# A change to a kernel

A Trainium2 kernel in Tile. Each change is traced through the code before it is run; then its result is given, and at the end why.

## The inputs

From the reference program:

~~~python
D_MODEL = 1024
BATCH = 1
SEQ = 512
DEPTH = 1
HEAD_DIM = 64
MOBA_HEADS = 8
NSA_HEADS = 8
NSA_GROUPS = 2
NSA_HPG = NSA_HEADS // NSA_GROUPS
N_HEADS_TOTAL = MOBA_HEADS + NSA_HEADS
MOBA_WIDTH = MOBA_HEADS * HEAD_DIM
NSA_WIDTH = NSA_HEADS * HEAD_DIM
NSA_KV_WIDTH = NSA_GROUPS * HEAD_DIM
MOBA_BLOCK = 256
MOBA_TOPK = 3
CMP_LEN = 32
CMP_STRIDE = 16
CMP_HIDDEN = 256
SEL_BLOCK = 64
SEL_TOPN = 16
WINDOW = 512
NUM_BUCKETS = 32
MAX_DISTANCE = 1024
Q_CHUNK = 64
EPS = 1e-6
NEG = -1e30
BIG = 1e30
SPLIT_SIZES = (MOBA_WIDTH, MOBA_WIDTH, MOBA_WIDTH, MOBA_WIDTH, NSA_WIDTH, NSA_KV_WIDTH, NSA_KV_WIDTH, NSA_KV_WIDTH, NSA_KV_WIDTH, NSA_KV_WIDTH, NSA_KV_WIDTH, 3 * NSA_HEADS, NSA_WIDTH, 2 * D_MODEL)
IN_WIDTH = sum(SPLIT_SIZES)
kernel_name = 'hybrid_moba_nsa_gated_block'
_drawn_inputs = setup_inputs
def setup_inputs(seed: int = 0) -> dict:
    key = jax.random.key(seed)
    ks = jax.random.split(key, 19)
    def normal(k, shape, s):
        return jax.random.normal(k, shape, jnp.float32) * s
    def gain(k, shape):
        return 1.0 + 0.1 * jax.random.normal(k, shape, jnp.float32)
    L = DEPTH
    flat = CMP_LEN * HEAD_DIM
    return {
        'x': normal(ks[0], (BATCH, SEQ, D_MODEL), 1.0),
        'norm_w': gain(ks[1], (L, D_MODEL)),
        'w_in': normal(ks[2], (L, D_MODEL, IN_WIDTH), D_MODEL ** -0.5),
        'q_norm_a': gain(ks[3], (L, HEAD_DIM)),
        'k_norm_a': gain(ks[4], (L, HEAD_DIM)),
        'q_norm_b': gain(ks[5], (L, HEAD_DIM)),
        'k_norm_cmp': gain(ks[6], (L, HEAD_DIM)),
        'k_norm_sel': gain(ks[7], (L, HEAD_DIM)),
        'k_norm_win': gain(ks[8], (L, HEAD_DIM)),
        'cmp_pos_k': normal(ks[9], (L, CMP_LEN, HEAD_DIM), 0.1),
        'cmp_w1_k': normal(ks[10], (L, flat, CMP_HIDDEN), flat ** -0.5),
        'cmp_w2_k': normal(ks[11], (L, CMP_HIDDEN, HEAD_DIM), CMP_HIDDEN ** -0.5),
        'cmp_pos_v': normal(ks[12], (L, CMP_LEN, HEAD_DIM), 0.1),
        'cmp_w1_v': normal(ks[13], (L, flat, CMP_HIDDEN), flat ** -0.5),
        'cmp_w2_v': normal(ks[14], (L, CMP_HIDDEN, HEAD_DIM), CMP_HIDDEN ** -0.5),
        'rel_bias': normal(ks[15], (NUM_BUCKETS, N_HEADS_TOTAL), 0.5),
        'w_branch_a': normal(ks[16], (L, MOBA_WIDTH, D_MODEL), MOBA_WIDTH ** -0.5),
        'w_branch_b': normal(ks[17], (L, NSA_WIDTH, D_MODEL), NSA_WIDTH ** -0.5),
        'w_out': normal(ks[18], (L, D_MODEL, D_MODEL), D_MODEL ** -0.5),
    }
def setup_inputs(seed=0):
    import zlib
    import numpy as np
    out = dict(_drawn_inputs(seed))
    spreads = {}
    factors = {'norm_w': 3.103,
     'q_norm_a': 8.0,
     'k_norm_a': 8.0,
     'q_norm_b': 8.0,
     'k_norm_cmp': 8.0,
     'k_norm_sel': 8.0,
     'k_norm_win': 8.0,
     'cmp_pos_k': 8.0,
     'cmp_pos_v': 7.002}
    for name, (base, spread) in spreads.items():
        noise = np.random.default_rng([zlib.crc32(name.encode()), seed]).standard_normal(out[name].shape)
        drawn = base * np.exp(spread * noise) if base else spread * noise
        out[name] = jnp.asarray(drawn.astype(out[name].dtype))
    for name, factor in factors.items():
        out[name] = (out[name] * factor).astype(out[name].dtype)
    return out
~~~

## The kernel

This version passes the check below. Parts that the changes do not touch are left out, as marked.

~~~python
import heapq
import itertools
from collections import deque
from contextlib import ExitStack
import numpy as np
import concourse.bass as bass
import concourse.tile as tile
from concourse import mybir
from concourse._compat import with_exitstack
F32 = mybir.dt.float32
F32R = mybir.dt.float32r
AF = mybir.ActivationFunctionType
ALU = mybir.AluOpType
AX = mybir.AxisListType
S = 512
D = 1024
DH = 64
P = 128
NT = S // P
KT = D // P
NEG = -1e30
EPS = 1e-6
TW = 640
NG = 16
C32 = 32
CMPH = 256
COFF, NCST = {}, 0
for _n, _w in (("ident", P), ("ii", DH), ("cmask", NT * C32), ("rowv", NT), ("hmask", 2), ("pos", 32), ("w2", 256)):
    COFF[_n] = (NCST, _w)
    NCST += _w
POFF = [0, 128, 384, 768]
WT = 560
NATT = 39
NW = 8
NRAW = 6
WGATES = False
WOUT = True
SCRATCH = 2048
NWARM = 44
LAT = 60
SHARE_A = 1.0
SHARE_F = 1.1
SHARE_C = 1.0
LAG = 20000
XR = 6000.0
MARGIN = 300
XQ = 1200
QA, KA_, VA, ZA, QB, KC, VC, KSL, VSL, KWN, VWN, GB, ZB, GM = (
    0, 512, 1024, 1536, 2048, 2560, 2688, 2816, 2944, 3072, 3200, 3328, 3352, 3864)
def tok_pieces():
    r = lambda a, n: list(range(a, a + n))
    d = {f"qk{p}": r(QA + 128 * p, 128) + r(KA_ + 128 * p, 128) for p in range(4)}
    d.update({f"v{i}": r(VA + 256 * i, 256) for i in range(2)})
    d.update({f"qb{i}": r(QB + 256 * i, 256) for i in range(2)})
    d["kb"] = r(KSL, 128) + r(KWN, 128) + r(GB, 24)
    d["vb"] = r(VSL, 128) + r(VWN, 128)
    return d
def chan_pieces():
    out = {"kc": KC, "vc": VC}
    for j in range(4):
        out[f"za{j}"] = ZA + 128 * j
        out[f"zb{j}"] = ZB + 128 * j
    for j in range(16):
        out[f"gm{j}"] = GM + 128 * j
    return out
def tok_layout():
    lay, n = {}, 0
    for name, cols in tok_pieces().items():
        lay[name] = (n, KT // 2, len(cols))
        n += KT // 2
    return lay, n
@with_exitstack
def hybrid_kernel(ctx: ExitStack, tc: tile.TileContext, x, x0, xT, wtok, wchan, gains, w1,
                  relone, wbr, wout, consts, out):
    nc = tc.nc
    cp = ctx.enter_context(tc.tile_pool(name="cp", bufs=1))
    wp = ctx.enter_context(tc.tile_pool(name="wp", bufs=NW))
    pg = ctx.enter_context(tc.tile_pool(name="pg", bufs=2, space=bass.MemoryType.PSUM))
    pss = ctx.enter_context(tc.tile_pool(name="pss", bufs=2, space=bass.MemoryType.PSUM))
    pst = ctx.enter_context(tc.tile_pool(name="pst", bufs=3, space=bass.MemoryType.PSUM))
    pso = ctx.enter_context(tc.tile_pool(name="pso", bufs=1, space=bass.MemoryType.PSUM))
    drp = ctx.enter_context(tc.tile_pool(name="drp", bufs=1, space=bass.MemoryType.DRAM))
    ET = mybir.EngineType
    ctx.enter_context(tc.manual_schedule(engines={ET.PE, ET.DVE, ET.Activation, ET.Pool, ET.SP}))
    uid = [0]
    def nm(s):
        uid[0] += 1
        return f"{s}{uid[0]}"
    now = [0.0]
    heap, seq = [], itertools.count()
    free = {"A": 1900.0, "D": 0.0, "P": 800.0, "Q": 400.0}
    OUT = {"A": 105, "D": 85, "P": 30}
    done, marked = {}, {}
    ap_ = ctx.enter_context(tc.tile_pool(name="att", bufs=NATT))
    sp = ctx.enter_context(tc.tile_pool(name="sp", bufs=2))
    RES = {"g": (pg, 2), "s": (pss, 2), "t": (pst, 3), "o": (pso, 1), "sb": (sp, 3), "gmt": (sp, 3), "nraw": (sp, 4),
           "ph": (sp, 3), "P": (sp, 2), "p0": (sp, 2), "T": (sp, 2), "pf": (sp, 2)}
    held = {k: [] for k in RES}
    waiters = {k: [] for k in RES}
    owner, keep = {}, []
    ENG = {"A": nc.scalar, "D": nc.vector, "d": nc.vector, "P": nc.gpsimd, "p": nc.gpsimd}
    lock = {"d": 0.0, "P": 0.0}
    def ca(n):
        return 93 + 0.834 * n
    def cap(n):
        return 51 + 0.834 * n
    def cd(n):
        return 65 + 1.045 * n
    def cg(n):
        return 180 + 2.08 * n
    def cm(n):
        return 4.5 + 0.4427 * n
    def either(n):
        return {"d": cd(n), "P": cg(n)}
    def ends(k, t, n):
        t = max(t, free[k.upper()])
        if k in lock:
            o = lock["d" if k == "P" else "P"]
            return max(t + n, o + n - 55 if o > t else 0.0)
        return (max(t, lock["d"]) if k == "p" else t) + n
    class Chain:
        def __init__(c, t=None, held=False):
            c.t = now[0] if t is None else t
            c.q = deque()
            c.held = held
        def start(c, t):
            c.t, c.held = t, False
            if c.q:
                c.push()
        def push(c):
            heapq.heappush(heap, (c.t, next(seq), c))
        def do(c, cost, fn, frees=None, slot=None):
            c.q.append((cost, fn, frees, slot))
            if len(c.q) == 1 and not c.held:
                c.push()
            return c
        def mark(c, *names):
            def f():
                for n in names:
                    done[n] = c.t
                    for fn in marked.pop(n, ()):
                        fn()
            return c.do(None, f)
        @staticmethod
        def after_mark(name, fn):
            if name in done:
                fn()
            else:
                marked.setdefault(name, []).append(fn)
        def call(c, fn):
            return c.do(None, fn)
        def step(c):
            cost, fn, frees, slot = c.q[0]
            if slot:
                t = room(slot)()
                if t is None:
                    waiters[slot].append(c)
                    return
                if t > c.t:
# ... lines 160 to 164 left out
            else:
                end, k = min((ends(k, c.t, n), k) for k, n in cost.items())
                if k in lock:
                    lock[k] = end
# ... lines 169 to 176 left out
        def ready(c):
            return None if c.q or c.held else c.t
    def dma(dst, src, n, t=None):
        nc.sync.dma_start(out=dst, in_=src)
        free["Q"] = max(free["Q"], (now[0] if t is None else t) + 1000) + max(450, n * P / 360)
        return free["Q"] + 1000
    def run_until(t):
        now[0] = max(now[0], t)
        while heap and heap[0][0] <= now[0]:
            heapq.heappop(heap)[2].step()
    def alloc(tag, name, shape=(P, 512), dt=F32):
        pool, n = RES[tag]
        t = pool.tile(list(shape), dt, name=nm(name), tag=tag, bufs=n)
        keep.append(t)
        h = held[tag]
        if len(h) >= n:
            h.remove(min((z for z in h if z[0] is not None), key=lambda z: z[0]))
        owner[id(t)] = o = [None, tag]
        h.append(o)
        return t
    def psum(tag, name, dt=F32):
        return alloc(tag, name, dt=dt)
    def release(t, when=None):
        o = owner[id(t)]
        o[0] = now[0] if when is None else when
        for c in waiters[o[1]]:
            c.t = max(c.t, o[0])
            c.push()
        waiters[o[1]].clear()
    def room(*tags):
        def f():
            r = 0.0
            for tag in tags:
                if len(held[tag]) >= RES[tag][1]:
                    t = [z[0] for z in held[tag] if z[0] is not None]
                    if not t:
                        return None
                    r = max(r, min(t))
            return r
        return f
    def need(*names):
        def f():
            t = [done.get(n) for n in names]
            return None if None in t else max(t)
        return f
    def all_of(*chains):
        def f():
            t = [c.ready() for c in chains]
            return None if None in t else max(t)
        return f
    class Group:
        def __init__(g, raws, outs):
            g.raws, g.outs = raws, outs
            g.uses = {}
            for o in outs:
                for z in (o,) if isinstance(o, int) else o[1:3]:
                    g.uses[z] = g.uses.get(z, 0) + 1
    class Stream:
        def __init__(w, entries, bufs, hi, lo):
            w.bufs, w.mk_hi, w.mk_lo = bufs, hi, lo
            w.raws, w.outs = [], []
            for e in entries:
# ... lines 239 to 242 left out
                else:
                    w.raws.append(e)
                    w.outs.append((None, 0, r0, o0))
            w.raw, w.out, w.chain, w.i, w.loaded, w.freed = {}, {}, {}, 0, 0, 0
            w.left, w.sums = {}, {}
        def load(w):
            i = w.loaded
            if i < len(w.raws) and i - w.freed < w.bufs:
                src, n = w.raws[i]
                t = wp.tile([P, WT], F32, name=nm("wr"), tag="wraw", bufs=NRAW)[:, :n]
                w.raw[i] = t, dma(t, src, 4 * n)
                w.loaded += 1
        def used(w, r, when=None):
            if r in w.sums:
                w.sums[r][2] -= 1
                if not w.sums[r][2]:
                    release(w.sums[r][0], when)
                return
            w.left[r] -= 1
            if not w.left[r]:
                w.freed += 1
                while w.loaded < len(w.raws) and w.loaded - w.freed < w.bufs:
                    w.load()
        def halves(w, c, i, n, raw, src):
            hi, lo = w.mk_hi()[:, :n], w.mk_lo()[:, :n]
            w.out[i] = hi, lo
            def f(e):
                if e is nc.scalar:
                    e.copy(hi, raw())
                else:
                    e.tensor_scalar(hi, raw(), 1.0, 1.0, op0=ALU.mult, op1=ALU.mult)
            c.do({"A": ca(n), "P": 78 + n}, f).mark((w, 0, i))
            c.do(either(n), lambda e: e.tensor_sub(lo, raw(), hi.bitcast(F32))).mark((w, 1, i))
            c.call(lambda: w.used(src, c.t))
        def split(w, upto):
            while len(w.chain) < min(upto, len(w.outs)):
                i = len(w.chain)
                g, k, r0, o0 = w.outs[i]
                o = 0 if g is None else g.outs[k]
                n = w.raws[r0][1]
                rs = [r0 + z for z in ((o,) if isinstance(o, int) else o[1:3]) if isinstance(z, int)]
                while w.loaded <= max(rs, default=-1):
                    assert w.loaded - w.freed < NRAW
                    w.load()
                for r in rs:
                    z = r - r0
                    w.left.setdefault(r, 1 if g is None else g.uses[z])
                if isinstance(o, int):
                    c = w.chain[i] = Chain(max(now[0], w.raw[r0 + o][1]))
                    w.halves(c, i, n, lambda t=w.raw[r0 + o][0]: t, r0 + o)
                    continue
                op, xa, xb, me, tag = o
                key = (o0, me)
                st = w.sums[key] = [None, [], g.uses.get(me, 0) + 1, None]
                c = w.chain[i] = Chain(held=True)
                ready = [max(now[0], *(w.raw[r][1] for r in rs))]
                wait = [w.sums[o0, z] for z in (xa, xb) if not isinstance(z, int)]
                get = lambda z, r0=r0, o0=o0: (w.raw[r0 + z][0] if isinstance(z, int) else w.sums[o0, z][0])
                idx = lambda z, r0=r0, o0=o0: r0 + z if isinstance(z, int) else (o0, z)
                def go(c=c, ready=ready, wait=wait):
                    if all(z[3] is not None for z in wait):
                        c.start(max(now[0], *ready, *(z[3] for z in wait)))
                def f(e, st=st, op=op, a=get(xa) if isinstance(xa, int) else xa, b=get(xb) if isinstance(xb, int) else xb,
                      get=get, tag=tag, n=n):
                    a, b = (z if not isinstance(z, str) else get(z) for z in (a, b))
                    st[0] = alloc(tag, "ws")
                    (e.tensor_add if op == "+" else e.tensor_sub)(st[0][:, :n], a, b)
                def after(c=c, st=st, xa=xa, xb=xb, idx=idx):
                    st[3] = c.t
                    for z in (xa, xb):
                        w.used(idx(z), c.t)
                    for fn in st[1]:
                        fn()
# ... lines 316 to 318 left out
                for z in pend:
                    z[1].append(go)
                if not pend:
                    go()
        def take(w, n, width):
            w.split(w.i + n)
            r = []
            for i in range(w.i, w.i + n):
                hi, lo = w.out.pop(i)
                r += [(hi[:, k:k + width], lo[:, k:k + width], w.chain[i])
                      for k in range(0, hi.shape[-1], width)]
            w.i += n
            return r
    def mm3(dst, sts, mvs, rows=1, start=True, stop=True, again=False):
        n = len(sts)
        cost = cm(dst.shape[-1]) * rows
        for k in range(0, n, rows):
            ks = range(k, k + rows)
            cs = {id(z[2]): z[2] for i in ks for z in (sts[i], mvs[i]) if z[2]}.values()
            if cs:
                yield all_of(*cs)
# ... lines 340 to 345 left out
    hh = cp.tile([P, KT, S], F32R, name="hh")
    hl = cp.tile([P, KT, S], F32R, name="hl")
    warm = cp.tile([P, 2], mybir.dt.bfloat16, name="warm")
    nc.gpsimd.memset(warm, 0.0)
    wcol = cp.tile([P, KT], F32, name="wcol")
    mhalf = cp.tile([P, 8], F32, name="mhalf")
    nc.gpsimd.memset(mhalf, -0.5)
    ones = cp.tile([P, 1], F32, name="ones")
    nc.gpsimd.memset(ones, 1.0)
    cst = cp.tile([P, NCST], F32, name="cst")
    gn = cp.tile([P, 6, DH], F32, name="gn")
    identr = cp.tile([P, P], F32R, name="identr")
    onesr = cp.tile([P, P], F32R, name="onesr")
    nc.vector.tensor_copy(onesr, ones.to_broadcast([P, P]))
    rx = cp.tile([P, NT], F32, name="rx")
    nrx = cp.tile([P, NT], F32, name="nrx")
    R = cp.tile([P, S], F32, name="R")
    nc.scalar.activation(R[:, :8], mhalf, AF.Exp)
    kcs = cp.tile([P, 2, 2, C32], F32R, name="kcs")
    gate = cp.tile([P, 24, NT], F32, name="gate")
    def cview(name):
        o, n = COFF[name]
        return cst[:, o:o + n]
# ... lines 369 to 375 left out
    def rsqrt_mean(c, dst, ss, n, w, parts=P):
        v = (lambda z: z() if callable(z) else z)
        c.do({"D": 70}, lambda e: e.tensor_scalar(v(ss), v(ss), 1.0 / n, EPS, op0=ALU.mult, op1=ALU.add))
        c.do({"p": 430 + 150 * w}, lambda e: e.tensor_tensor(v(dst), v(ss), mhalf[:parts, :w], op=ALU.pow))
    def att(name, dt=F32R):
        return ap_.tile([P, 512], dt, name=nm(name), tag="a")
# ... lines 382 to 385 left out
    def load_x(k):
        xat[k] = dma(xts[k], xT[(k - 1) * P:k * P, :], 2048)
    now[0] = 700.0
    xat[0] = dma(first[:, :S + KT], x0, 2080)
    pw = pg.tile([P, 512], F32, name="pw", tag="g")
    for _ in range(NWARM):
        nc.tensor.matmul(pw[:, :P], warm[:, :1].to_broadcast([P, P]), warm[:, :1].to_broadcast([P, P]), start=True,
                         stop=True)
    def x_split(k):
        w = w8[:, k:k + 1]
        c = Chain(xat[k])
        c.do({"A": 613}, lambda e: e.activation(hh[:, k, :], xts[k], AF.Copy, scale=w)).mark(f"xh{k}")
        c.do({"d": 666}, lambda e: e.scalar_tensor_tensor(hl[:, k, :], xts[k], w, hh[:, k, :].bitcast(F32),
                                                          op0=ALU.mult, op1=ALU.subtract),
             first if k == KT - 1 else None).mark(f"xl{k}")
    sq_sum = att("sq", F32)
    sums = Chain(0.0)
    def x_square(k):
        c, b = Chain(xat[k] + XQ), {}
        def f(e):
            b["t"] = alloc("gmt", "xsq") if k else sq_sum
            e.activation(b["t"], xts[k], AF.Square)
        def add():
            sums.do(None, lambda t=c.t: setattr(sums, "t", max(sums.t, t)))
            if k:
                sums.do(either(512), lambda e: e.tensor_add(sq_sum, sq_sum, b["t"]), lambda: b["t"])
            if k == KT - 1:
                sums.mark("sq")
        c.do({"A": ca(512)}, f, None, "gmt" if k else None).call(add)
    rx_todo = []
    def with_rx(fn):
        if "rx" in done:
            fn()
        else:
            rx_todo.append(fn)
    def x_rms():
        yield need("sq")
        yield room("o")
        ps = psum("o", "pss")
        for t in range(NT):
            nc.tensor.matmul(ps[:, t:t + 1], sq_sum[:, t * P:(t + 1) * P], ones, start=True, stop=True)
        yield 856
        c = Chain(now[0] + 230)
        c.do({"D": 70}, lambda e: e.tensor_scalar(rx, ps[:, :NT], 1.0 / D, EPS, op0=ALU.mult, op1=ALU.add), ps)
        c.do({"p": 1030}, lambda e: e.tensor_tensor(rx, rx, mhalf[:, :NT], op=ALU.pow))
        c.mark("rx").call(lambda: [fn() for fn in rx_todo])
        x_diag(c)
    def x_diag(c):
        c.call(lambda: setattr(c, "t", max(c.t, done["ident"])))
        c.do({"p": 160}, lambda e: e.tensor_scalar(nrx, rx, -1.0, 1.0, op0=ALU.mult, op1=ALU.mult))
        rh, rl = (cp.tile([P, NT], dt_, name=n_) for n_, dt_ in (("rxh", F32R), ("rxl", F32)))
# ... lines 437 to 446 left out
    def x_rows():
        yield need("dg")
        yield room("t")
        ps = psum("t", "prx")
        for i in range(2):
            nc.tensor.matmul(ps, onesr, dg[i], start=(i == 0), stop=(i == 1))
        yield cm(S) * 2
        Chain(now[0] + 230).do({"A": 478}, lambda e: e.copy(R, ps), ps).mark("R")
    tlay, _ = tok_layout()
    cnames = list(chan_pieces())
    def tok_tiles(name):
        i0, nt, n = tlay[name]
        return [(wtok[i0 + i][:, :2 * n], 2 * n) for i in range(nt)]
    def chan_tiles(name):
        return [(wchan[cnames.index(name), i], 512) for i in range(2)]
    ORDER_T = ("v0", "qk0", "qk1", "kc", "qk2", "vc", "v1", "qk3", "qb0", "kb", "vb", "za0", "za1", "qb1", "za2", "za3", "zb0", "zb1", "zb2", "zb3")
    tiles = []
# ... lines 464 to 491 left out
    W = Stream(tiles, NRAW - 1, lambda: wp.tile([P, WT], F32R, name=nm("wh"), tag="whi"),
               lambda: wp.tile([P, WT], F32R, name=nm("wl"), tag="wlo"))
    W1 = Stream([(w1[kv, q], 512) for kv in range(2) for q in range(8)], 1, lambda: att("vh"), lambda: att("vl"))
    def ahead(f):
        W.split(W.i + min(4, int(f * 4 + 0.8)))
# ... lines 497 to 526 left out
    def gemm_chan(name, emit):
        ws = W.take(2, P)
        yield need("R")
        yield room("g")
        ps = psum("g", "pgc")
        i = 0
        for c in mm3(ps, ws, [(hh[:, k, :], hl[:, k, :], None) for k in range(KT)]):
            yield c
            if not callable(c):
                i += 1
                ahead(i / KT / 2)
        emit(ps)
    def val(z):
        return z() if callable(z) else z
    def split(ch, dst, src, frees=None):
        ch.do({"A": ca(256)}, lambda e: e.copy(dst[:, :, 0, :], val(src)))
        ch.do(either(256), lambda e: e.tensor_sub(dst[:, :, 1, :], val(src), dst[:, :, 0, :].bitcast(F32)), frees)
    def norm_split(ch, dst, ps, t, g0):
        b = {}
        def f0(e):
            b["raw"] = alloc("nraw", "nraw", (P, 4, DH))
            b["xn"] = sp.tile([P, 4, DH], F32, name=nm("nxn"), tag="nxn", bufs=4)
            b["ss"] = sp.tile([P, 4], F32, name=nm("nss"), tag="nss", bufs=4)
            b["r"] = sp.tile([P, 4], F32, name=nm("nr"), tag="nr", bufs=4)
            e.activation(b["raw"], ps[:, :256].rearrange("p (h d) -> p h d", h=4), AF.Copy, scale=rx[:, t:t + 1])
        def f1(e):
            if g0 == 2:
                e.tensor_mul(b["xn"], b["xn"], gn[:, g0, :].unsqueeze(1).to_broadcast([P, 4, DH]))
            else:
                x4 = b["xn"].rearrange("p (a b) d -> p a b d", a=2)
                e.tensor_mul(x4, x4, gn[:, g0:g0 + 2, :].unsqueeze(2).to_broadcast([P, 2, 2, DH]))
# ... lines 558 to 564 left out
    def hl4(t):
        return t.rearrange("p (h s d) -> p h s d", s=2, d=DH)
    toks = {}
    def proj_norm(name, g0, tags="gggg"):
        toks[name] = [None] * NT
        def emit(t, ps):
            toks[name][t] = att(name)
            ch = Chain(now[0] + 230)
            if name == "kb":
                e_ = sp.tile([P, 24], F32, name=nm("ge"), tag="ge", bufs=4)
# ... lines 575 to 577 left out
                def g1(e):
                    e.tensor_scalar_add(e_, e_, 1.0)
                    e.reciprocal(gate[:, :, t], e_)
                ch.do({"D": 300}, g1)
            ch.mark(f"{name}.{t}")
        yield from gemm_tok(name, emit, tags)
    def proj_v(name, first=False):
        toks[name] = [None] * NT
        def emit(t, ps):
            toks[name][t] = att(name)
            ch = Chain(now[0] + 230)
            dst, src, r = hl4(toks[name][t]), ps[:, :256].rearrange("p (h d) -> p h d", d=DH), rx[:, t:t + 1]
            ch.do({"A": 358}, lambda e: e.activation(dst[:, :, 0, :], src, AF.Copy, scale=r))
            ch.do({"D": 396}, lambda e: e.scalar_tensor_tensor(
                dst[:, :, 1, :], src, r, dst[:, :, 0, :].bitcast(F32), op0=ALU.mult, op1=ALU.subtract), ps)
            ch.mark(f"{name}.{t}")
        yield from (gemm_first if first else gemm_tok)(name, emit)
    def toks_of(name):
        return need(*(f"{name}.{t}" for t in range(NT)))
    rtab = drp.tile([NG, 16, TW], F32, name="rtab")
# ... lines 598 to 609 left out
        def f():
            done["rtab"] = dma(rtab.rearrange("(two c) h v -> (c h) two v", two=2),
                               rt.unsqueeze(1).to_broadcast([P, 2, TW]), 5120)
            release(rt, now[0] + 2300)
        c.call(f)
    def load_bias(h):
        T = alloc("T", "T")
        row = rtab[0, h:h + 1, :]
        t = dma(T, bass.AP(tensor=row.tensor, offset=row.offset + P - 1,
                           ap=[[16 * TW - P // NG, NG], [-1, P // NG], [1, S]]), 2048)
        return T, t
    xws = {}
    def compress_w(kv):
        st = xws[kv] = []
        b = {}
        def emit(ps):
# ... lines 626 to 629 left out
                    def f(e, g=g, l=l, v=v):
                        if not g and not l:
                            b["X"] = alloc("gmt", "X", (P, 2, 256))
                        e.tensor_mul(b["X"][64 * l:64 * l + 64, g, :], v(ps), v(R))
                    ch.do({"D": 335}, f, ps if g and l else None, None if g or l else "gmt")
            for i8 in range(2):
                XW = att("XW", F32).rearrange("p (i g c) -> p i g c", g=2, c=C32)
# ... lines 637 to 649 left out
    def compress_h(kv):
# ... lines 651 to 664 left out
        hs = sp.tile([P, CMPH], F32, name=nm("hs"), tag="c1", bufs=1)
# ... lines 666 to 673 left out
        t1 = sp.tile([P, P], F32, name=nm("gt"), tag="c2")
# ... lines 675 to 680 left out
        G = t1
        if kv:
            yield room("gmt")
            G = alloc("gmt", "Gv", (P, 4, 4, C32))
# ... lines 685 to 688 left out
    def compress_k2(G):
# ... lines 690 to 694 left out
        kr = sp.tile([64, DH], F32, name="kr", tag="c4", bufs=1)
        sq = sp.tile([64, DH], F32, name="ksq", tag="c5", bufs=1)
        ss = sp.tile([64, 1], F32, name="kss", tag="nss", bufs=4)
        r = sp.tile([64, 1], F32, name="kr1", tag="nr", bufs=4)
        kh = sp.tile([64, 2, DH], F32, name="kh", tag="c6", bufs=1)
# ... lines 700 to 715 left out
    def compress_v2(G):
# ... lines 717 to 724 left out
        vr = sp.tile([P, 2, DH], F32, name="vr", tag="c8", bufs=1)
        vh = sp.tile([P, 2, 2, DH], F32R, name="vh", tag="c9", bufs=1)
# ... lines 727 to 736 left out
    def stack(srcs):
        pt = psum("t", "pq", F32R)
        for t in range(NT):
            nc.tensor.transpose(pt[:, t * P:(t + 1) * P], srcs[t], identr)
        return pt
    def heads(name, i):
        return [toks[name][t][:, i * P:(i + 1) * P] for t in range(NT)]
    def copy_on(e, dst, src):
        e.copy(dst, src) if e is nc.scalar else e.tensor_copy(dst, src)
    def q_stack(box, srcs):
        yield room("t")
        pt = stack(srcs)
        yield 4 * 85
        qs = att("qs")
        box.append((qs, Chain(now[0] + 230).do({"A": 478, "D": 600}, lambda e: copy_on(e, qs, pt.bitcast(F32)), pt)))
# ... lines 752 to 763 left out
                def f(e, dst=first[:, i, :], src=z[:, :P].bitcast(F32)):
                    if e is nc.scalar:
                        e.copy(dst, src)
                    else:
                        e.tensor_scalar(dst, src, 1.0, 1.0, op0=ALU.mult, op1=ALU.mult)
                c.do({"A": ca(P), "P": 78 + P}, f)
        box.append((ks, kx, c))
    class Unit:
        def __init__(u, q, ks, v, T, gate, first, last, before=None, after=None):
            u.q, u.ks, u.v, u.T, u.gate = q, ks, v, T, gate
            u.first, u.last, u.before, u.after = first, last, before, after
            u.c, u.p = {}, {}
            u.p0 = u.st = u.mate = u.both = None
        def stats(u):
            if u.st is None:
                u.st = sp.tile([P, 3, NT], F32, name=nm("sst"), tag="sst", bufs=4)
            return u.st
        def start(u):
            yield room("P")
            u.pb = alloc("P", "P", (P, 1280))
        def qk(u, b):
# ... lines 785 to 808 left out
            u.c[b] = u.soft(c, b, z)
        def bias(u, c, b, sps, frees, T, last=False):
            z, L, st = {}, P * (b + 1), u.stats()
            def f(e):
                z["sb"] = alloc("sb", "sb")
                e.tensor_tensor_reduce(z["sb"][:, :L], sps[:, :L], T[:, S - L:], scale=-1.0, scalar=3e38, op0=ALU.add,
                                       op1=ALU.min, accum_out=st[:, 0, b:b + 1])
                if last:
                    release(T, c.t)
            c.do({"D": cd(L)}, f, frees, "sb")
            return z
# ... lines 820 to 823 left out
            def f(e):
                if b == 0 and u.p0 is True:
                    u.p0 = alloc("p0", "p0", (P, P))
                e.activation(pv(), z["sb"][:, :L], AF.Exp, bias=st[:, 0, b:b + 1], scale=-1.0,
                             accum_out=st[:, 1, b:b + 1])
# ... lines 829 to 833 left out
        def tr(u, kb):
# ... lines 835 to 846 left out
            if kb < 3:
                def f(e):
                    z["t"] = alloc("ph", "ph", dt=F32R)
                    z["w"] = z["t"][:, :w], sp.tile([P, S], F32R, name=nm("pl"), tag="pl", bufs=3)[:, :w]
                    e.copy(z["w"][0], pt[:, :w])
# ... lines 852 to 854 left out
                def f(e):
                    z["t"] = alloc("pf", "pf", (P, P))
                    z["w"] = z["t"],
                    copy_on(e, z["t"], pt[:, :w])
# ... lines 859 to 879 left out
    O = [None]
# ... lines 881 to 891 left out
        def f(e):
            z["t"] = alloc("gmt", "ot", (DH, S))
            e.copy(z["t"], O[64:128, :])
        ch.do({"A": 478}, f, None, "gmt")
        def f(e):
            e.tensor_add(y[row:row + 64, :], O[0:64, :], z["t"])
            release(O, ch.t)
# ... lines 899 to 901 left out
    def y_try(k):
        if ("ys",) + k in done and ("zs",) + k in done:
            y, z, hi, lo = ys[k], zs[k], att("yh"), att("yl")
            ch = Chain(max(done[("ys",) + k], done[("zs",) + k]))
            ch.do(either(512), lambda e: e.tensor_mul(y, y, z))
            ch.do({"A": ca(512)}, lambda e: e.copy(hi, y))
            ch.do(either(512), lambda e: e.tensor_sub(lo, y, hi.bitcast(F32)))
            ch.mark(("y",) + k)
            yhl[k] = hi, lo, ch
    def moba_units():
        us = []
# ... lines 913 to 915 left out
            def pre(h=h, p=p, i=i, box=box):
                yield toks_of(f"qk{p}")
                yield toks_of(f"v{h // 4}")
                yield from q_stack(box["q"], heads(f"qk{p}", i))
                yield from k_stack(box["k"], heads(f"qk{p}", 2 + i))
                yield late
                yield need("rtab")
                yield room("T")
                box["T"] = load_bias(h)
# ... lines 925 to 928 left out
    def nsa_units(g):
        us = []
        box = {"q": [], "k": [], "c": []}
        def pre0():
# ... lines 933 to 956 left out
            m = sp.tile([P, 16], F32, name=nm("cm"), tag="cm")
            s3 = sc.rearrange("p i b c -> p (i b) c")
            bc = lambda z: z.unsqueeze(2).to_broadcast([P, 16, C32])
            den = sp.tile([P, 16], F32, name=nm("cd"), tag="cd")
# ... lines 961 to 970 left out
            def f(e):
                z["t"] = alloc("gmt", "pc", (P, NT, 4, C32))
                e.tensor_mul(z["t"].rearrange("p b i c -> p i b c"), sc, d4.unsqueeze(3).to_broadcast([P, 4, NT, C32]))
# ... lines 974 to 984 left out
        def pre1():
            yield box["pcc"].ready
            for j in range(2):
                yield room("t")
                pt = psum("t", "pct", F32R)
                for b in range(NT):
                    nc.tensor.transpose(pt[:, b * P:(b + 1) * P],
                                        box["pcs"][j][:, b].rearrange("p i s c -> p (i s c)"), identr)
                yield 4 * 85
                ch = att("ch")
                box["c"].append((ch, Chain(now[0] + 230).do({"A": 478, "D": 600}, lambda e, ch=ch, pt=pt: copy_on(
                    e, ch, pt.bitcast(F32)), pt)))
        for i in range(4):
            h = 4 * g + i
            for br in range(2):
                def before(o, i=i):
                    ch, c = box["c"][i // 2]
                    yield c.ready
                    nc.tensor.matmul(o, vz[g][:, i % 2, :], ch, start=False, stop=True)
                    yield cm(S)
                def pre(i=i, h=h, br=br):
                    if i == 0 and br == 0:
                        yield from pre0()
                    elif br == 0:
                        yield late
                        yield room("T")
                        box["T", i] = load_bias(8 + h)
                    if i == 0 and br == 1:
                        yield from pre1()
# ... lines 1014 to 1016 left out
                if br:
                    lead = us[-1][1]
                    lead.mate, u.p0 = u, True
                    lead.both = lambda: (box["both"], box["k"][1][2])
                us.append((pre, u))
        return us
    def late():
        return 0.0
    def attention():
        units = moba_units() + nsa_units(0) + nsa_units(1)
        pres = [p() for p, _ in units]
        yield from pres[0]
        yield from pres[1]
        prev = None
        def until_cost(g, n):
            if n in lates:
                return
            for v in g:
                if v is late:
                    lates.add(n)
                    return
                yield v
                if not callable(v):
                    return
        lates = set()
        for n in range(len(units) + 1):
            u = units[n][1] if n < len(units) else None
            nxt = pres[n + 2] if n + 2 < len(units) else iter(())
            if u:
                yield from u.start()
            for s in range(NT):
                if u:
                    yield from u.qk(NT - 1 - s)
                if prev:
                    yield from prev.tr(s)
                    if s > 1:
                        yield from prev.pv(s - 2)
                yield from until_cost(nxt, n)
            if prev:
                yield from prev.pv(2)
                yield from prev.pv(3)
            yield from nxt
            prev = u
        if WGATES:
            x_again()
    def zgate(m, j):
        z = zs[m, j] = att("zs", F32)
        def emit(ps):
            b = {}
            def f(e):
                b["t"] = alloc("gmt", "th")
                e.activation(b["t"], z, AF.Tanh, scale=0.5)
            ch = Chain(now[0] + 230).do({"D": 602}, lambda e: e.tensor_mul(z, ps, R), ps)
            ch.do({"A": ca(512)}, f, None, "gmt")
            ch.do({"d": 602}, lambda e: e.scalar_tensor_tensor(z, b["t"], 1.0, z, op0=ALU.add, op1=ALU.mult),
                  lambda: b["t"])
            ch.mark(("zs", m, j)).call(lambda: y_try((m, j)))
        yield from gemm_chan(f"z{m}{j}", emit)
    gms = {}
    def gmgate(w, j):
        t = att("gm", F32)
        def emit(ps):
            c = Chain(now[0] + 230).do({"D": 602}, lambda e: e.tensor_mul(t, ps, R), ps)
            gms[w, j] = t, c.do({"A": ca(512)}, lambda e: e.activation(t, t, AF.Tanh, scale=0.5))
        yield from gemm_chan(f"gm{8 * w + j}", emit)
    TX = {}
    def xrows(k):
        return xT[(k - 1) * P:k * P, :] if k else x0[:, :S]
    def x_again():
        for k in range(4):
            xs = []
            for i in range(2):
                t = att("xa", F32)
                c = Chain(dma(t, xrows(k + 4 * i), 2048))
                c.do({"A": 613}, lambda e, t=t, k=k, i=i: e.activation(t, t, AF.Copy, scale=wcol[:, k + 4 * i:k + 4 * i + 1]))
                xs.append((t, c))
            (x1, c1), (x2, c2) = xs
            ta, tb = att("ta", F32), att("tb", F32)
            ts = [(z, att("th"), att("tl")) for z in (ta, tb)]
            h = (slice(0, 256), slice(256, 512))
            c = Chain(held=True)
            c.do(either(256), lambda e, x1=x1, ta=ta: e.tensor_sub(ta[:, h[0]], x1[:, h[1]], x1[:, h[0]]))
            c.do(either(256), lambda e, x2=x2, ta=ta: e.tensor_sub(ta[:, h[1]], x2[:, h[1]], ta[:, h[0]]))
            c.do(either(256), lambda e, x1=x1, x2=x2, tb=tb: e.tensor_sub(tb[:, h[0]], x2[:, h[1]], x1[:, h[1]]))
            c.do(either(256), lambda e, x2=x2, ta=ta, tb=tb: e.tensor_sub(tb[:, h[1]], x2[:, h[0]], ta[:, h[1]]))
            for z, hi, lo in ts:
                c.do({"A": ca(512)}, lambda e, z=z, hi=hi: e.copy(hi, z))
                c.do(either(512), lambda e, z=z, hi=hi, lo=lo: e.tensor_sub(lo, z, hi.bitcast(F32)))
            c.mark(("T", k))
            c2.call(lambda c=c, c1=c1, c2=c2: c.start(max(c1.t, c2.t)))
            for n_ in range(4):
                _, hi, lo = ts[n_ // 2]
                TX[n_ + 1, k] = hi[:, h[n_ % 2]], lo[:, h[n_ % 2]], None
    def gate_pair(w, j):
# ... lines 1111 to 1118 left out
        def run(p_, z_, first):
            ws = W.take(1, P)
            W.split(W.i + 3)
            if first:
                yield room("g")
                ps[z_] = psum("g", "pgw")
            yield from mm3(ps[z_][:, :256], ws, mv[p_], start=first, again=not first)
        def act(z_, name, col):
            def f(e):
                if name == "c1":
                    b["u"] = alloc("gmt", "cu")
                elif name == "c5":
                    b["v"] = alloc("gmt", "c5")
                b[name] = (b["u"] if name != "c5" else b["v"])[:, col]
                e.copy(b[name], ps[z_][:, :256])
            return Chain(now[0] + 230).do({"A": ca(256)}, f, None, "gmt" if name != "u2" else None)
        yield from run(1, "a", True)
        c1 = act("a", "c1", h[0])
        yield from run(5, "b", True)
        c5 = act("b", "c5", h[0])
        yield c1.ready
        yield from run(6, "a", False)
        u2 = act("a", "u2", h[1])
        yield c5.ready
        yield from run(3, "b", False)
        yield u2.ready
        c12 = Chain(now[0] + 230).do({"D": cd(256)}, lambda e: e.tensor_add(t1[:, h[1]], b["u2"], ps["b"][:, :256]), lambda: ps["b"])
        yield from run(7, "a", False)
        c22 = Chain(now[0] + 230).do({"D": cd(256)}, lambda e: e.tensor_add(t2[:, h[1]], b["c5"], ps["a"][:, :256]),
                                     lambda: b["v"])
        yield c12.ready
        yield from run(2, "c", True)
        c = Chain(now[0] + 230).do({"D": cd(256)}, lambda e: e.tensor_add(t1[:, h[0]], b["c1"], ps["c"][:, :256]),
                                   lambda: ps["c"]).call(lambda: release(b["u"], c.t))
        c.do(either(512), lambda e: e.tensor_mul(t1, t1, R))
        gms[w, j] = t1, c.do({"A": ca(512)}, lambda e: e.activation(t1, t1, AF.Tanh, scale=0.5))
        yield c22.ready
        yield from run(4, "a", False)
        d = Chain(now[0] + 230).do({"D": cd(256)}, lambda e: e.tensor_mul(t2[:, h[0]], ps["a"][:, :256], R[:, h[0]]), lambda: ps["a"])
        d.do(either(256), lambda e: e.tensor_mul(t2[:, h[1]], t2[:, h[1]], R[:, h[1]]))
        gms[w, j + 1] = t2, d.do({"A": ca(512)}, lambda e: e.activation(t2, t2, AF.Tanh, scale=0.5))
    def branch(w, j):
# ... lines 1161 to 1171 left out
        yield gc.ready
        return Chain(max(now[0] + 230, gc.t)).do({"D": 602}, lambda e: e.scalar_tensor_tensor(
            g, g, 1.0, ps, op0=ALU.add, op1=ALU.mult), ps)
    def load_consts():
# ... lines 1176 to 1188 left out
    def gemms():
        yield from proj_v("v0", True)
        yield from proj_norm("qk0", 0, "ttto")
        yield from bias_rows()
        yield from x_rows()
        yield from proj_norm("qk1", 0)
        yield from compress_w(0)
        yield from proj_norm("qk2", 0)
        yield from compress_w(1)
        yield from proj_v("v1")
        yield from proj_norm("qk3", 0)
        yield from proj_norm("qb0", 2)
        yield from proj_norm("kb", 4)
        yield from proj_v("vb")
        yield from zgate("a", 0)
        yield from zgate("a", 1)
        yield from proj_norm("qb1", 2)
        yield from zgate("a", 2)
        yield from zgate("a", 3)
        yield from zgate("b", 0)
        yield from zgate("b", 1)
        yield from zgate("b", 2)
        yield from zgate("b", 3)
        xr = {}
        ms = []
        for j in range(8):
            yield from gmgate(0, j)
            yield from branch(0, j)
        fs = []
        for j in range(8):
            if not WGATES:
                yield from gmgate(1, j)
            elif j % 2 == 0:
                yield from gate_pair(1, j)
            if WOUT and j == 6:
                m_sums(0, fs)
                m_sums(1, fs)
            if j == 6:
                for t in range(0, NT, 2):
                    yield room("P")
                    xp = alloc("P", "xr", (P, 1280))
                    for i in range(2):
                        xr[t + i, 0] = xp[:, i * 512:(i + 1) * 512]
                        dma(xr[t + i, 0], x[(t + i) * P:(t + i + 1) * P, :512], 2048)
            ch = yield from branch(1, j)
            g0, g1, a, b = gms[0, j][0], gms[1, j][0], att("mh"), att("ml")
            ch.do(either(512), lambda e, g0=g0, g1=g1: e.tensor_add(g0, g0, g1))
            fs.append((g0, ch.mark(("m", j))))
            ch.do({"A": ca(512)}, lambda e, g0=g0, a=a: e.copy(a, g0))
            ch.do(either(512), lambda e, g0=g0, a=a, b=b: e.tensor_sub(b, g0, a.bitcast(F32)))
            ms.append((a, b, ch))
            if WOUT and j >= 6:
                m_sums(j - 4, fs)
        yield from (last_wino if WOUT else last)(ms, xr)
    mt = {}
    def m_sums(k, fs):
        (x1, _), (x2, cx) = fs[k], fs[k + 4]
        h = (slice(0, 256), slice(256, 512))
        ta, tb = att("ma", F32), att("mb", F32)
        ts = [(z, att("mh"), att("ml")) for z in (ta, tb)]
        c, d = Chain(held=True), Chain(held=True)
        c.do(either(256), lambda e: e.tensor_add(ta[:, h[0]], x1[:, h[1]], x2[:, h[1]]))
        c.do(either(256), lambda e: e.tensor_sub(ta[:, h[1]], ta[:, h[0]], x1[:, h[0]]))
        c.call(lambda: d.start(c.t))
        d.do(either(256), lambda e: e.tensor_sub(tb[:, h[0]], x1[:, h[0]], x1[:, h[1]]))
        d.do(either(256), lambda e: e.tensor_sub(tb[:, h[1]], x2[:, h[0]], ta[:, h[1]]))
        for q, (z, hi, lo) in zip((c, d), ts):
            q.do({"A": ca(512)}, lambda e, z=z, hi=hi: e.copy(hi, z))
            q.do(either(512), lambda e, z=z, hi=hi, lo=lo: e.tensor_sub(lo, z, hi.bitcast(F32)))
        def poll():
            c.start(max(now[0], done["m", k + 4]))
        Chain.after_mark(("m", k + 4), poll)
        for n_ in range(4):
            _, hi, lo = ts[n_ // 2]
            mt[n_ + 1, k] = hi, lo, (c, d)[n_ // 2], 256 * (n_ % 2)
    def last_wino(ms, xr):
# ... lines 1265 to 1267 left out
        def st(p_, t):
            if p_ in (1, 2, 4):
                r, k0 = {1: (0, 0), 2: (0, 4), 4: (2, 4)}[p_]
                z = slice((r + t) * P, (r + t + 1) * P)
                return [(a[:, z], b[:, z], ch) for a, b, ch in ms[k0:k0 + 4]]
            r = []
            for k in range(4):
                hi, lo, ch, o = mt[{5: 1, 6: 2, 7: 3, 3: 4}[p_], k]
                z = slice(o + t * P, o + (t + 1) * P)
                r.append((hi[:, z], lo[:, z], ch))
            return r
        for c in range(2):
            ps, rd = {}, {}
            def add(z_, t, r, half, end=False, free=False, c=c, ps=ps):
                xv = xr[r, half][:, c * 256:(c + 1) * 256]
                src = ps[z_, t]
                ch = Chain(now[0] + 230).do({"D": 335}, lambda e: e.scalar_tensor_tensor(
                    xv, src[:, :256], 0.25, xv, op0=ALU.mult, op1=ALU.add), src if free else None)
                if end:
                    ch.call(lambda: dma(out[r * P:(r + 1) * P, (c + 2 * half) * 256:(c + 2 * half + 1) * 256], xv, 1024))
                return ch
            for p_, z_, first in ((1, "a", True), (5, "b", True), (6, "a", False), (3, "b", False), (7, "a", False),
                                  (2, "c", True), (4, "a", False)):
                ws = W.take(2, 256)
                for t in range(2):
# ... lines 1293 to 1300 left out
                    rd[z_, t] = {1: lambda: add("a", t, t, 0), 5: lambda: add("b", t, t + 2, 1),
                                 6: lambda: add("a", t, t, 1), 3: lambda: add("b", t, t, 1, True, True),
                                 7: lambda: add("a", t, t + 2, 1, True), 2: lambda: add("c", t, t, 0, True, True),
                                 4: lambda: add("a", t, t + 2, 0, True, True)}[p_]()
    def last(ms, xr):
        for c in range(4):
            ws = W.take(4, 256)
            if c == 0:
                for t in range(NT):
                    xr[t, 1] = att("xr", F32)
                    dma(xr[t, 1], x[t * P:(t + 1) * P, 512:], 2048)
            st = [[(a[:, t * P:(t + 1) * P], b[:, t * P:(t + 1) * P], ch) for a, b, ch in ms] for t in range(NT)]
            pss_ = {}
            for t in range(NT):
                if c == 0 and t == 0:
                    for i in range(2):
                        yield room("g")
                        pss_[i] = psum("g", "po")
                        yield from mm3(pss_[i][:, :256], st[i][:7], ws[:7], stop=False)
                if t in pss_:
                    yield from mm3(pss_[t][:, :256], st[t][7:], ws[7:], start=False)
                    ps = pss_[t]
                else:
                    yield room("g")
                    ps = psum("g", "po")
                    yield from mm3(ps[:, :256], st[t], ws)
                ahead((t + 1) / NT)
                xv = xr[t, c // 2][:, (c % 2) * 256:(c % 2 + 1) * 256]
                ch = Chain(now[0] + 230).do({"D": 335}, lambda e, xv=xv, ps=ps: e.scalar_tensor_tensor(
                    xv, ps[:, :256], 0.25, xv, op0=ALU.mult, op1=ALU.add), ps)
                ch.call(lambda t=t, c=c, xv=xv: dma(out[t * P:(t + 1) * P, c * 256:(c + 1) * 256], xv, 1024))
    def cmp():
        yield from compress_h(0)
        yield from compress_h(1)
    class Run:
        def __init__(r, gen, share):
            r.gen, r.share, r.vt, r.wait, r.live = gen, share, 0.0, lambda: 0.0, True
    Chain(xat[0]).do({"p": 100}, lambda e: e.tensor_copy(wcol, w8))
    W.bufs += 1
    for k in range(1, KT):
        if k % 2:
            W.load()
        load_x(k)
    W.load()
    W.bufs -= 1
    for k in range(KT):
        x_split(k)
        x_square(k)
    Chain(XR).call(load_consts)
    now[0] = 3500.0
    A, F, C, X = Run(attention(), SHARE_A), Run(gemms(), SHARE_F), Run(cmp(), SHARE_C), Run(x_rms(), 100.0)
    runs = [X, A, F, C]
    while any(r.live for r in runs):
        live = [r for r in runs if r.live]
        ws = [(r, r.wait()) for r in live]
        ok = ([r for r, w in ws if w is not None and w + MARGIN <= now[0]] or
              [r for r, w in sorted(((r, w) for r, w in ws if w is not None and w <= now[0]), key=lambda z: z[1])[:1]])
        if not ok:
            ts = [w for _, w in ws if w is not None] + ([heap[0][0]] if heap else [])
            assert ts, "every stream waits"
            run_until(min(ts))
            continue
        r = min(ok, key=lambda q: q.vt)
        low = min(q.vt for q in ok if q is not r) if len(ok) > 1 else r.vt
        v = next(r.gen, None)
        if v is None:
            r.live = False
        elif callable(v):
            r.wait = v
        else:
            r.wait = lambda: 0.0
            r.vt = max(r.vt, low - LAG) + v / r.share
            run_until(now[0] + v)
    print("FEND",now[0])
    while heap:
        run_until(heap[0][0])
    print("ALLEND", now[0]/1000, {k:round(v/1000,1) for k,v in free.items()})
def _consts():
    i = np.arange(S)
    edges = np.array([16, 21, 27, 35, 46, 59, 77, 99, 128, 166, 216, 280, 363, 470])
    dist = S - 1 - i
    bucket = np.where(dist < 16, dist, 16 + (dist[:, None] >= edges[None, 1:]).sum(1))
    onehot = (np.arange(32)[:, None] == bucket[None, :]).astype(np.float32)
    ident = np.eye(P, dtype=np.float32)
    ii = np.concatenate([np.eye(64, dtype=np.float32)] * 2, 0)
    t = np.arange(NT)[None, :] * P + np.arange(P)[:, None]
    c = np.arange(C32)
    cmask = np.where(16 * c[None, None, :] + 31 <= t[:, :, None], 0.0, NEG).astype(np.float32)
    rowv = (t >= 31).astype(np.float32)
    hmask = (np.arange(P)[:, None] // 64 == np.arange(2)[None, :]).astype(np.float32)
    return onehot, dict(ident=ident, ii=ii, cmask=cmask.reshape(P, -1), rowv=rowv, hmask=hmask)
def _layout(inp):
    f = {k: np.asarray(v) for k, v in inp.items()}
    w_in = f["w_in"][0]
    lay, n = tok_layout()
    wtok = np.zeros((n, P, WT), np.float32)
    for name, cols in tok_pieces().items():
        i0, nt, m = lay[name]
        wtok[i0:i0 + nt, :, :2 * m] = w_in[:, cols].reshape(nt, 2, P, m).transpose(0, 2, 1, 3).reshape(nt, P, 2 * m)
    ch = lambda w: w.reshape(-1, 4, P, P).transpose(0, 2, 1, 3).reshape(-1, P, 4 * P)
    wchan = np.stack([ch(w_in[:, c:c + P]) for c in chan_pieces().values()])
    gains = np.concatenate([f[k][0] for k in ("q_norm_a", "k_norm_a", "q_norm_b", "k_norm_cmp",
                                               "k_norm_sel", "k_norm_win")])
    posT = np.stack([f[k][0].reshape(16, 2, DH).transpose(1, 2, 0).reshape(P, 16)
                     for k in ("cmp_pos_k", "cmp_pos_v")], 1)
    w1 = np.stack([f[k][0].reshape(8, 2, P, CMPH).transpose(0, 2, 1, 3).reshape(8, P, 512)
                   for k in ("cmp_w1_k", "cmp_w1_v")])
    w2 = np.stack([f[k][0].reshape(2, P, DH).transpose(1, 0, 2) for k in ("cmp_w2_k", "cmp_w2_v")], 1)
    wbr = np.stack([np.concatenate([ch(f[k][0][:, j * P:(j + 1) * P]) for k in ("w_branch_a", "w_branch_b")], 0)
                    for j in range(8)])
    wo = f["w_out"][0].reshape(4, 2, P, 4, 256).transpose(3, 0, 2, 1, 4).reshape(4, 4, P, 512)
    onehot, cd = _consts()
    cd.update(pos=posT.reshape(P, -1), w2=w2.reshape(P, -1))
    d = dict(x=f["x"][0], xT=f["x"][0].T[P:],
             x0=np.concatenate([f["x"][0].T[:P], f["norm_w"][0].reshape(KT, P).T], 1), wtok=wtok, wchan=wchan, gains=gains, w1=w1,
             relone=np.tile(np.concatenate([np.tile(f["rel_bias"], 8), onehot], 1), (2, 1)), wbr=wbr, wout=wo,
             consts=np.concatenate([cd[k] for k in COFF], 1))
    return {k: np.ascontiguousarray(v) for k, v in d.items()}
_ORDER = ["x", "x0", "xT", "wtok", "wchan", "gains", "w1", "relone", "wbr", "wout", "consts"]
def kernel(**inputs):
    import concourse.bacc as bacc
    from concourse.bass_utils import run_bass_kernel_spmd
    lay = _layout(inputs)
    nc = bacc.Bacc("TRN2", target_bir_lowering=False, num_devices=1, dynamic_dma_scratch_size=SCRATCH)
    arrays, args = {}, []
    for name in _ORDER:
        a = lay[name]
        arrays[f"in_{name}"] = a
        args.append(nc.dram_tensor(f"in_{name}", a.shape, mybir.dt.from_np(a.dtype), kind="ExternalInput").ap())
    args.append(nc.dram_tensor("out_y", (S, D), F32, kind="ExternalOutput").ap())
    with tile.TileContext(nc, schedule_with_timeline_sim=True) as tc:
        hybrid_kernel(tc, *args)
    r = run_bass_kernel_spmd(nc, [arrays], core_ids=[0])
    return r.results[0]["out_y"].reshape(1, S, D)
~~~

## The check

Each version is built for the chip and then run in the instruction-level simulator with its race detector on. The run must end, and the outputs must be finite and agree with the reference within bounds. A version can fail by a data race, a semaphore race, a deadlock, NaN or inf, wrong values, a read of memory that it has not written, or a refusal by the build. The simulator fills memory that was never written with NaN and refuses most reads of bytes that still belong to an earlier tile. Tile gives a tile its slot at its first write; tiles of one tag take their slots in the order in which the code first writes them, while other ready work may be reordered; a deadlock over slots is found when the kernel is built.

## Change 1, to the kernel above

~~~diff
--- before.py
+++ after.py
@@ -33,7 +33,7 @@
 NATT = 39
 NW = 8
 NRAW = 6
-WGATES = False
+WGATES = True
 WOUT = True
 SCRATCH = 2048
 NWARM = 44
~~~

### Trace

1. The single hunk sets `WGATES = True`. Three printed places depend on it: `if WGATES: x_again()` at the end of `attention()`, `elif j % 2 == 0: yield from gate_pair(1, j)` in `gemms()`, and the skipped `gmgate(1, j)`. Touched are tag "a" (pool `ap_`, `NATT = 39` slots of [128,512]), tag "gmt", PSUM tag "g", SP loads of `xrows`, and the weight list built in omitted lines. No shape or constant changes otherwise.

2. Who writes the sources of `x_again`? `dma(t, xrows(k + 4 * i), 2048)` fills each `xa`: rows of `xT`, or `x0[:, :S]` for k=0, each [128,512]. The scale is a `wcol` column, written by the early `tensor_copy(wcol, w8)`. The operands are SBUF, so "P" steps are legal.

3. Can chain `c` read `x1` before its scaling is issued? `c` is held until `c2.call(... c.start(max(c1.t, c2.t)))`. The load for `c1` is issued before the load for `c2` on the modelled queue, so `c1` has the earlier time and pops from the heap first. The order closes.

4. PSUM "g" in `gate_pair`: "a" and "b" take both slots. `ps["b"]` is released by `c12`, and `yield c12.ready` precedes `run(2, "c", True)`. "c" therefore finds a slot, and "a" is released at the final `d` chain. The reads of partial sums are waited for with `c1.ready`, `u2.ready` and so on before the next accumulation. How `again` is used lies in `mm3`, omitted.

5. Slots of tag "a" added by `x_again`: per k there are two `xa`, `ta`, `tb`, and `ts = [(z, att("th"), att("tl")) ...]`, which is four split tiles. Over k = 0..3 that is 32 allocations. `xa`, `ta`, `tb` die after the splits, but `TX[n_ + 1, k]` keeps 4 x 4 = 16 tiles as matmul operands. The line building `mv` in `gate_pair` is omitted; `TX` is the printed product of `x_again`, and `run` uses `mv[p_]` for all seven products at each of j = 0, 2, 4, 6. Its last use is hence at j = 6.

6. Does the unchanged code leave 16 slots spare? In the w=1 phase the other long holders are: the b half of `yhl`, 4 pairs = 8 tiles, read by every `branch(1, j)` if branch takes its operands from there (its body is omitted, but `y_try` prepares these pairs once); the eight `gms[0, j]` tiles, kept as `g0` in `fs` until `m_sums`, whose first call is at j == 6; and `mh`, `ml`, two per j, kept in `ms` for `last_wino`.

7. Calibration of that count with `WGATES` off. Before j=6: 8 + 8 + 1 + 12 = 29. Two `m_sums` add 4 lasting splits each and release two `g0` each, giving about 33; `ms` for j=6 makes 35. The third `m_sums` peaks near 39, after `x1`, `x2` and `ta` go. This stays within `NATT = 39`, as it must in a passing version, and by this count the margin is essentially zero.

8. With `WGATES` on, by trips. After j=0: 16 + 8 + 8 + 2 = 34, plus second gate tile `gms[1, 1]` if it is also in "a". After j=1: 36. After j=2: 38. At j=3: 16 + 8 + 8 + 8 = 40 against 39 slots. By the start of `gate_pair(1, 6)` the `ms` pairs of j = 0..5 make 16 + 8 + 8 + 12 = 44.

9. Who could free a slot for the fortieth tile? The `TX` tiles need `gate_pair(1, 4)` and `gate_pair(1, 6)`; `yhl` needs `branch(1, 7)`; `g0` needs `m_sums` at j == 6; `ms` needs `last_wino`. All are issued after the waiting write. The waiting `e.copy(a, g0)` sits on the scalar queue, a strict FIFO according to the Trainium skill's TensorE page. `gate_pair` needs `e.copy(b[name], ps[z_][:, :256])` on that same engine behind it. The cycle is: scalar copy waits for a slot, the slot waits for later matmuls, those wait for later scalar copies.

10. Does the Python model prevent it? `att()` uses no `room`, `held` or `RES` entry, so nothing delays issue until a slot is free. Nothing printed breaks the cycle.

11. Ranking: the slot overflow holds on any schedule, as first writes follow code order; the operand reads and PSUM handovers close. The weight list and `mv` are unseen and might hold another fault, but the forecast is a slot deadlock found while building.

Verdict before the run: it deadlocks (chance of passing: 5 in 100).

### Result

The version deadlocked.

~~~text
DeadlockException: Deadlock detected!
Tile ml1401_5732 (needed by I-5807, InstTensorTensor from kernel.py::1238) is waiting for a slot of tag 'a' of pool 'att' (bufs=39); all of that tag's slots are held by gm1037_4335, gm1098_4551, gm1156_4755, gm1215_4963, gm1293_5178, gm1307_5262, gm946_3991, gm986_4154, mh1353_5510, mh1359_5535, mh1394_5706, mh1400_5731, ml1354_5511, ml1360_5536, ml1395_5707, th1263_5142, th1265_5144, th1271_5152, th1273_5154, th1279_5162, th1281_5164, th1287_5172, th1289_5174, tl1264_5143, tl1266_5145, tl1272_5153, tl1274_5155, tl1280_5163, tl1282_5165, tl1288_5173, tl1290_5175, yh1050_4388, yh1167_4800, yh12 [cut]
Tile wr1425_5846 (needed by I-5847, InstDMACopy from kernel.py::180) is waiting for a slot of tag 'wraw' of pool 'wp' (bufs=6); all of that tag's slots are held by wr1380_5634, wr1387_5669, wr1411_5775, wr1412_5777, wr1418_5811, wr1421_5830.
Tile pgw1424_5841 (needed by I-5842, InstMatmult from kernel.py::342) is waiting for a slot of tag 'g' of pool 'pg' (bufs=2); all of that tag's slots are held by pgw1404_5735, pgw1410_5761.
If the tiles on a line above must be live at the same time, raise bufs= for their tag or give some of them another tag.
  line 1431, in kernel: with tile.TileContext(nc, schedule_with_timeline_sim=True) as tc:
~~~

## Trying a fix

Steps 8 and 9 found this. The held list starts with eight gm, sixteen th/tl, four mh and three ml; it is cut in the yh. The fortieth tile is ml1401, written by the subtraction, not by step 9's copy. Repair: write early mh/ml pairs after the last gate_pair.

~~~diff
--- before.py
+++ after.py
@@ -1216,4 +1216,5 @@
             yield from branch(0, j)
         fs = []
+        off = []
         for j in range(8):
             if not WGATES:
@@ -1221,4 +1222,8 @@
             elif j % 2 == 0:
                 yield from gate_pair(1, j)
+            if WGATES and j == 6:
+                for fn in off:
+                    fn()
+                yield all_of(*(z[2] for z in ms))
             if WOUT and j == 6:
                 m_sums(0, fs)
@@ -1235,6 +1240,11 @@
             ch.do(either(512), lambda e, g0=g0, g1=g1: e.tensor_add(g0, g0, g1))
             fs.append((g0, ch.mark(("m", j))))
-            ch.do({"A": ca(512)}, lambda e, g0=g0, a=a: e.copy(a, g0))
-            ch.do(either(512), lambda e, g0=g0, a=a, b=b: e.tensor_sub(b, g0, a.bitcast(F32)))
+            def halve(g0=g0, a=a, b=b, ch=ch):
+                ch.do({"A": ca(512)}, lambda e: e.copy(a, g0))
+                ch.do(either(512), lambda e: e.tensor_sub(b, g0, a.bitcast(F32)))
+            if WGATES and j < 6:
+                off.append(halve)
+            else:
+                halve()
             ms.append((a, b, ch))
             if WOUT and j >= 6:
~~~

Until gate_pair(1, 6) tag "a" should hold 16 + 8 + 8 tiles and two gate tiles, 34 of 39; the g0 tiles stay live for m_sums anyway. Afterwards the TX tiles are dead and twelve deferred halves bring the count to about 30 before m_sums, one above the count with WGATES off, because gms[1, 7] already exists. The third m_sums can then touch 39. That thin margin and the unseen gate_pair operands are the main risks. Chance of passing: 66 in 100.

The patched version passed the check.

The pass confirms that deferring the `mh`/`ml` writes of j < 6 removes the overflow, and so cures it, with `WGATES` on; it was not run on a chip. The forecast's counts were not printed, and they rest on left-out lines of `gate_pair` and `branch`. Given up is the overlap of those splits with the earlier gate pairs. The added `yield all_of` was not tested alone and may order more than needed.

## Why change 1 failed

The deciding rule comes from the message and from how Tile hands out slots at first writes: tiles of one tag that must be live together may not exceed `bufs`, and a waiting write needs a last reader that can still issue before it. Before the change no `TX` tiles existed, so the long-lived tiles of the second gate phase fitted into the 39 slots.

On a chip. The build stops while the instructions are being ordered, so no program exists and nothing reaches a chip.

The trace in hindsight. Steps 5, 8 and 10 decided it: 16 lasting `TX` tiles, the count of 40 against 39 at j=3, and an `att()` that consults no `room`.

One statement is false. Step 9: "The waiting `e.copy(a, g0)` sits on the scalar queue", with its cycle "scalar copy waits for a slot". The copy's tile holds the thirty-ninth slot; the write that waits is I-5807, an InstTensorTensor, which `either(512)` puts on the vector or Pool engine. The message prints neither which of the two it is nor the queue order that closes the cycle.

Step 9 is also loose where it says that `g0` needs `m_sums` at j == 6: the `g0` tiles of j = 3 and j = 7 wait for the call with k = 3 at j == 7, which is later still and leaves the conclusion as it is.

Steps 4, 5 and 6 rested on left-out lines of `mm3`, `gate_pair` and `branch`. The held list settles that the `TX` splits and the `yh` tiles it names were still allocated. The patched version passes with `TX` kept, so the weight list and `mv`, which step 11 left open, hide no further fault that the check finds.

To carry over. When a change keeps extra tiles live in a shared tag, count the live tiles trip by trip against `bufs`, tile by tile in first-write order, and, where the count exceeds `bufs`, check that the last readers of at least one holder can issue before the write that would wait.
